# A change to a kernel

A Trainium2 kernel in raw Bass. Each change is traced through the code before it is run; then its result is given, and at the end why.

## The inputs

From the reference program:

~~~python
D_MODEL = 1024
BATCH = 1
SEQ = 512
DEPTH = 2
N_Q_HEADS = 8
N_KV_HEADS = 2
HEAD_DIM = 64
Q_GROUP = N_Q_HEADS // N_KV_HEADS
WINDOW = 128
BLOCK = 128
ROPE_THETA = 500000.0
ROT_DIM = HEAD_DIM // 4
ATTN_WIDTH = N_Q_HEADS * HEAD_DIM
KV_WIDTH = N_KV_HEADS * HEAD_DIM
NEG_INF = -1e30
CONV_WIDTH = D_MODEL // 2
CONV_K = 3
SSM_WIDTH = D_MODEL // 2
SSM_GROUP = 16
SSM_GROUPS = SSM_WIDTH // SSM_GROUP
SSM_STATE = 64
DT_MIN = 1e-3
DT_MAX = 1e-1
N_BRANCH = 3
GATE_WIDTH = N_BRANCH * D_MODEL
FFN_HIDDEN = -(-8 * D_MODEL // (3 * 256)) * 256
NORM_EPS = 1e-6
IN_SIZES = (ATTN_WIDTH, KV_WIDTH, KV_WIDTH, CONV_WIDTH, CONV_WIDTH, CONV_WIDTH, SSM_WIDTH, GATE_WIDTH)
IN_COLS = sum(IN_SIZES)
IN_SPLITS = tuple(int(v) for v in np.cumsum(IN_SIZES)[:-1])
DEPTH_2 = 1
V_DIM = 2 * HEAD_DIM
N_HEADS = D_MODEL // V_DIM
D_QK = 2 * N_HEADS * HEAD_DIM
D_V = N_HEADS * V_DIM
D_CONV = D_MODEL
CONV_WIDTH_2 = 31
D_FF = 4 * D_MODEL
N_BRANCH_2 = 2
N_MOD = 6
Q_BLOCK = 128
def setup_inputs(seed=0):
    out = dict(first_inputs(seed))
    for name, value in second_inputs(seed + 1).items():
        if name != "x":
            out[name + "_2"] = value
    return out
def setup_inputs(seed=0):
    import zlib
    import numpy as np
    out = dict(_drawn_inputs(seed))
    spreads = {}
    factors = {'ssm_a_re': 200.0,
     'lambda_q2_2': 8.0,
     'lambda_k2_2': 8.0,
     'b_gate': 4.754,
     'attn_sinks': 3.469,
     'ssm_a_im': 40.224,
     'ssm_b_re': 55.024,
     'ssm_b_im': 55.296,
     'ssm_c_re': 56.288,
     'ssm_c_im': 55.144,
     'ssm_log_dt': 44.096}
    for name, (base, spread) in spreads.items():
        noise = np.random.default_rng([zlib.crc32(name.encode()), seed]).standard_normal(out[name].shape)
        drawn = base * np.exp(spread * noise) if base else spread * noise
        out[name] = __import__('jax').numpy.asarray(drawn.astype(out[name].dtype))
    for name, factor in factors.items():
        out[name] = (out[name] * factor).astype(out[name].dtype)
    return out
~~~

## The kernel

This version passes the check below. Parts that the changes do not touch are left out, as marked.

~~~python
import concourse.bass as bass
from concourse import mybir
from contextlib import ExitStack, contextmanager
import itertools
import math
F32 = mybir.dt.float32
F32R = mybir.dt.float32r
ALU = mybir.AluOpType
ACT = mybir.ActivationFunctionType
AX = mybir.AxisListType
P = 128
T = 512
NB = T // P
D = 1024
KD = D // P
# ... lines 16 to 18 left out
SLOTS = 4
# ... lines 20 to 29 left out
ADA_W = 512
ADA_BLOCKS = 6 * 1024 // ADA_W
# ... lines 32 to 65 left out
class Count:
    def __init__(self, eng, sem, reached=0):
        self.eng, self.sem, self.base, self.k = eng, sem, 0, reached
    def done(self, ins):
        ins.then_inc(self.sem, 1)
        self.k += 1
        self.eng.wait_ge(self.sem, self.base + self.k)
# ... lines 73 to 76 left out
        for c, per in counts.items():
            c.base, c.k = start[c] + i * per, 0
        yield i
        for c, per in counts.items():
            assert c.k == per, (c.sem, c.k, per)
    for c, per in counts.items():
        c.base, c.k = 0, start[c] + n * per
def build(nc, d):
    with ExitStack() as top:
        stage = [""]
        def sb(stack, name, shape, dt=F32):
            return stack.enter_context(nc.sbuf_tensor("sb_" + stage[0] + name, shape, dt))
# ... lines 89 to 97 left out
        ident = sb(top, "ident", [P, P])
        band = sb(top, "band", [P, 2 * P])
        ones = sb(top, "ones", [P, 2])
# ... lines 101 to 107 left out
        (a_hi, a_hi_32), (a_lo, a_lo_32), (b_hi, b_hi_32), (b_lo, b_lo_32), (c_pair, c_pair_32) = (
            both_kinds(n) for n in ("a_hi", "a_lo", "b_hi", "b_lo", "c_pair"))
# ... lines 110 to 112 left out
        norm_gains = sb(top, "norm_gains", [P, 2, KD])
        ps = top.enter_context(nc.psum_tensor("ps", [P, 8, T], F32))
# ... lines 115 to 136 left out
        next_square = sem("next_square")
# ... lines 138 to 153 left out
        before = [0]
        def place(u, turn0):
            return (before[0] + u) % SLOTS, turn0 + (before[0] + u) // SLOTS
        def load_unit(sp, u, src, turn0=0):
# ... lines 158 to 164 left out
        def round_unit(act, u, turn0=0):
# ... lines 166 to 170 left out
        def rest_unit(pool, u, turn0=0):
# ... lines 172 to 177 left out
        def multiply_unit(pe, u, outs, rhs, first, last, turn0=0, only=None, ready=None, between=None,
                          tile_done=None):
# ... lines 180 to 200 left out
        def multiplied(eng, u, turn0=0):
# ... lines 202 to 206 left out
        def dve_add_squares(dve, steps, sq, before=0, turn=0):
# ... lines 208 to 212 left out
        def pe_sum(pe, sq, bank, sem_in=None, value=0, n_sq=1):
# ... lines 214 to 220 left out
        def dve_mean(dve, bank, turn, c_mean, width=NB, div=D):
# ... lines 222 to 239 left out
        def dve_rest(dve, steps, tiles, gain, h_hi, h_lo, sq, total=0):
# ... lines 241 to 285 left out
        SUM_BANK, SPREAD_BANK = 7, 6
# ... lines 287 to 353 left out
        s_exp = sem("s_exp")
# ... lines 355 to 397 left out
        mod_read = sem("mod_read")
        out_done = sem("out_done")
        gt_free = sem("gt_free")
        up_free = sem("up_free")
        th_done = sem("th_done")
        hid_hi_done = sem("hid_hi_done")
        hid_lo_done = sem("hid_lo_done")
        down_free = sem("down_free")
# ... lines 406 to 408 left out
        ada_par = sem("ada_par")
        ada_th = sem("ada_th")
        ada_step = sem("ada_step")
        ada_used = sem("ada_used")
        ada_full = sem("ada_full")
        ada_parts = sem("ada_parts")
        ada_kept = sem("ada_kept")
# ... lines 416 to 418 left out
        piece_hi, piece_used, lo_pool, lo_dve = ssm_y, ssm_y_free, arg_done, frac_done
# ... lines 420 to 425 stand in the diff
            parts, part_kept]
        in_ffn = [sem("ffn_" + n) for n in (
            'x_ready', 'row_kept', 'scaled', 'next_hi', 'next_square', 'dve_step', 'squares', 'square_sum',
# ... lines 429 to 444 left out
        def mixer1(l, loaded, rounded, following):
# ... lines 446 to 448 left out
            with ExitStack() as st:
# ... lines 450 to 499 left out
                with nc.Block(no_gpsimd_drain=True) as block:
# ... lines 501 to 551 left out
                    def _(pe):
# ... lines 553 to 639 left out
                        for gi, (name, p) in enumerate(G1):
# ... lines 641 to 673 left out
                            for i in range(n_u):
# ... lines 675 to 681 left out
                                def between():
                                    if a == 1 and i == 0:
                                        probs(0)
                                    if gi == 1 and i == 0:
                                        if l:
                                            pe_spread(pe, rstd, SPREAD_BANK, rstd_done, 0)
                                        else:
                                            pe.wait_ge(const_in, 32)
                                            pe_sum(pe, ga, SUM_BANK, square_sum, 1)
                                    if gi == 1 and i == 1 and l == 0:
                                        pe_spread(pe, rstd, SPREAD_BANK, rstd_done, 0)
# ... lines 693 to 906 left out
                    def _(dve):
# ... lines 908 to 1033 left out
                        def turns(ct):
# ... lines 1035 to 1237 left out
        def ffn1_first(l, loaded, rounded, following):
            chunks, ups, per = CHUNKS1, 4, 6
            down_at, up_at = (2, 5), (0, 1, 3, 4)
            peeled = 3
            n_rounds = (chunks - peeled - 2) // 2
            first_u = ups + (peeled - 1) * per
            ahead = 2
            total = ups + (chunks - 1) * per + 2
            last = chunks - 1
            last_u = ups + (last - 1) * per
            assert (2 * per) % SLOTS == 0 and peeled + 2 * n_rounds + 2 == chunks
            turns = 2 * per // SLOTS
# ... lines 1250 to 1253 left out
            with ExitStack() as st:
# ... lines 1255 to 1260 left out
                ada_sums = sb(st, "ada_sums", [P, ADA_BLOCKS * ADA_W])
                c_col = sb(st, "c_col", [P, 3, 8])
                b_ada = sb(st, "b_ada", [P, 4 * ADA_BLOCKS])
                of_parts = [ada[:, 0, n * T:(n + 1) * T] for n in range(3)]
                part_banks = [ps[:, 4 + n, :] for n in range(3)]
                with nc.Block(no_gpsimd_drain=True) as block:
                    @block.sync
                    def _(sp):
                        def load_up(c, u, turn0, i):
                            rows = slice(512 * (i % 2), 512 * (i % 2) + 512)
                            load_unit(sp, u, d["w_ffn_in"][l, rows, bass.ds(c * 256 + (FFN if i >= 2 else 0), 256)], turn0)
# ... lines 1272 to 1279 stand in the diff
                                    load_up(c, u + n, turn0, up_at.index(n))
                        def load_ada(block):
                            if not (isinstance(block, int) and block == 0):
                                sp.wait_ge(ada_used, block)
                            for k in range(2):
                                src = d["w_ada2"][512 * k:512 * k + 512, bass.ds(block * ADA_W, ADA_W)]
                                sp.dma_start(ada[:, k, :].rearrange("p (k n) -> p k n", k=4),
                                             src.rearrange("(k p) n -> p k n", p=P)).then_inc(ada_in[k], 16)
                        for n in range(loaded, ups):
# ... lines 1289 to 1306 stand in the diff
                            load_down(last - 1 + n % 2, last_u + ups + n, 0, n // 2)
                        for n in range(SLOTS):
                            load_unit(sp, total + n, following(n))
# ... lines 1310 to 1321 left out
                    def _(pe):
                        h = [(h_hi[:, i, :], h_lo[:, i, :]) for i in range(KD)]
                        def go_up(c, u, turn0, i):
                            b = 2 * (i // 2)
                            if i % 2 == 0 and not (isinstance(c, int) and c == 0):
                                pe.wait_ge(up_free if i else gt_free, c)
# ... lines 1328 to 1333 left out
                            def between():
                                if isinstance(c, int) and c == 0 and i == 1:
                                    pe_spread(pe, rstd, SPREAD_BANK, rstd_done, 0)
                            multiply_unit(pe, u, [ps[:, b, :], ps[:, b + 1, :]], h[4 * k:4 * k + 4], k == 0, k == 1, turn0,
                                          ready=ready, between=between)
                        def go_down(c, u, turn0, i, parity, bank=4, start=True, stop=True, tile_done=None):
                            multiply_unit(pe, u, [ps[:, bank + o, :] for o in range(4)],
                                          [(hid_hi[:, parity, k, :], hid_lo[:, parity, k, :]) for k in range(2)],
                                          start, stop, turn0, tile_done=tile_done)
                        def chunk(c, u, turn0, parity):
                            for n in range(per):
                                if n in down_at:
                                    i = down_at.index(n)
                                    if i == 0:
                                        pe.wait_ge(hid_lo_done, c)
                                    if i or not (isinstance(c, int) and c == 1):
                                        pe.wait_ge(down_free, 2 * (c - 1) + i)
                                    go_down(c - 1, u + n, turn0, i, 1 - parity)
                                else:
                                    go_up(c, u + n, turn0, up_at.index(n))
# ... lines 1354 to 1357 left out
                        for c in range(1, peeled):
                            chunk(c, ups + (c - 1) * per, 0, c % 2)
                        with pe.Fori(0, n_rounds) as i:
                            for n in range(2):
# ... lines 1362 to 1376 stand in the diff
                                c = 16 * at + NB * m
# ... lines 1378 to 1387 stand in the diff
                        go_down(last - 1, last_u + ups + 2, 0, 1, (last - 1) % 2, bank=LAST_DOWN_BANK, stop=False)
                        go_down(last, last_u + ups + 3, 0, 1, last % 2, bank=LAST_DOWN_BANK, start=False,
                                tile_done=None)
                    @block.scalar
                    def _(act):
# ... lines 1393 to 1397 left out
                        act.wait_ge(ada_par, 32)
                        act.activation(c_col[:, 1, :], c_col[:, 0, :], ACT.Tanh, scale=0.5).then_inc(ada_th, 1)
                        def gate(c, u, turn0):
# ... lines 1401 to 1403 left out
                            else:
                                act.wait_ge(gt_free, c)
                            tanh.done(act.activation(th[:, :, :], ps[:, 0:2, :], ACT.Tanh, scale=0.5))
                        def hidden(c, parity):
                            act.wait_ge(up_free, c + 1)
                            hid.done(act.activation(hid_hi[:, parity, :, :], act_in[:, :, :], ACT.Copy))
                        def chunk(c, u, turn0, parity):
                            for n in range(per):
                                round_unit(act, u + n + ahead, turn0)
                                if n == up_at[1]:
                                    gate(c, u + n, turn0)
                            hidden(c, parity)
# ... lines 1416 to 1426 left out
                        with rounds(act, n_rounds, {tanh: 2, hid: 2}) as i:
                            for n in range(2):
                                chunk(2 * i + (peeled + n), first_u + n * per, i * turns, (peeled + n) % 2)
                        chunk(last - 1, last_u - per, 0, (last - 1) % 2)
                        for n in range(ups):
# ... lines 1432 to 1441 stand in the diff
                        act_next(act, range(4), next_gain, a_hi, [b_hi_32[:, kt, :] for kt in range(4)], lambda kt: act.wait_ge(down_free, 2 * last - 1))
                        round_unit(act, total + 2)
                    @block.vector
                    def _(dve):
# ... lines 1446 to 1455 left out
                        def add_ada(block):
                            out = ada_sums[:, bass.ds(block * ADA_W, ADA_W)]
                            for kt in range(KD):
                                if kt % 4 == 0:
                                    dve.wait_ge(ada_in[kt // 4], 16 * block + 16)
                                src, w = ada[:, kt // 4, ADA_W * (kt % 4):ADA_W * (kt % 4) + ADA_W], c_col[:, 2, kt:kt + 1]
                                if kt == 0:
                                    ada_steps.done(ts(out, src, w, None, ALU.mult))
                                else:
                                    (au if kt == KD - 1 else ada_steps).done(stt(out, src, w, out, ALU.mult, ALU.add))
                        def gated(c):
                            dve.wait_ge(th_done, c + 1)
                            gf.done(stt(act_in[:, :, :], th[:, :, :], 1.0, ps[:, 0:2, :], ALU.add, ALU.mult))
# ... lines 1469 to 1471 left out
                        def hidden_rest(c, parity):
                            dve.wait_ge(hid_hi_done, c + 1)
                            hl.done(tt(hid_lo[:, parity, :, :], act_in[:, :, :], hid_hi[:, parity, :, :].bitcast(F32),
                                       ALU.subtract))
                        def add_down(u, turn0, i):
# ... lines 1477 to 1486 stand in the diff
                                    raised(c, u + n, turn0)
                                    hidden_rest(c, parity)
                        rstd_row = row[:, :].unsqueeze(1).to_broadcast([P, 2, T])
                        nd = Count(dve, normed)
# ... lines 1491 to 1497 stand in the diff
                        Count(dve, scaled).done(tt(ps[:, 0:2, :], ps[:, 0:2, :], rstd_row, ALU.mult))
                        dve_normed(dve, nd, range(4, KD), gain, sq)
                        gated(0)
                        dve_normed_rest(dve, range(0, 4), len(rest), sq, h_hi, h_lo)
                        multiplied(dve, 3)
                        step.done(tt(ps[:, 2:4, :], ps[:, 2:4, :], rstd_row, ALU.mult))
# ... lines 1504 to 1521 stand in the diff
                        for at in (0, 16, 32):
                            dst, b, src = mod[:, at:at + 16], b_ada[:, at:at + 16], ps[:, 7, at:at + 16]
                            (Count(dve, mod_read) if at == 32 else step).done(
                                tt(dst.rearrange("p (g m) -> p g m", m=NB), src.rearrange("p (m g) -> p g m", m=NB),
# ... lines 1526 to 1530 left out
        def ffn1_last(l, loaded, rounded, following):
            chunks, plain = CHUNKS1, 2
            mixes = chunks - plain
            pieces, products = 9, 7
# ... lines 1535 to 1540 left out
            tail = pieces * mixes
            total = tail + 2
            first_u = 4
# ... lines 1544 to 1556 left out
            with ExitStack() as st:
                hid = sb(st, "f_hid", [P, 2, 2, 4, 256], F32R)
                th = sb(st, "f_th", [P, 4, 256])
                act_in = sb(st, "f_act_in", [P, 4, 256])
                kept_sums = sb(st, "f_kept", [P, 4, T])
# ... lines 1562 to 1567 stand in the diff
                    return t.rearrange("p (t c) -> p t c", c=P)
                def quarter(k, m):
# ... lines 1570 to 1576 left out
                with nc.Block(no_gpsimd_drain=True) as block:
                    @block.sync
                    def _(sp):
# ... lines 1580 to 1598 left out
                        for n, name in enumerate(("norm_final", "pre_norm1")):
                            sp.dma_start(norm_gains[:, n, :], d["par2"][:, P2[name][0]:P2[name][1]]).then_inc(ada_par, 16)
# ... lines 1601 to 1644 left out
                    def _(pe):
# ... lines 1646 to 1654 left out
                        bank = {M1: 0, M2: 0, M4: 1, M6: 2, M7: 2, M5: 3, M3: 3}
                        def go_up(c, u, i):
                            b = 2 * (i // 2)
                            if i % 2 == 0 and c:
                                pe.wait_ge(up_free if i else gt_free, c)
# ... lines 1660 to 1665 left out
                            def between():
                                if c == 0 and i == 1:
                                    pe_spread(pe, rstd, SPREAD_BANK, rstd_done, 0)
# ... lines 1669 to 1710 left out
                        pe.wait_ge(hid_lo_done, 1)
# ... lines 1712 to 1714 left out
                        pe.wait_ge(down_free, 1)
                        multiply_unit(pe, 9, downs, first_hid, True, True)
                        for r in range(mixes):
                            last = r == mixes - 1
                            if r == 0:
                                pe.wait_ge(gt_free, 2)
                            else:
                                pe.wait_ge(up_free, 2 * r + 1)
# ... lines 1723 to 1728 left out
                            pe.wait_ge(hid_lo_done, 2 * r + 2)
                            pe.wait_ge(down_free, 2 * r + 2)
                            down(piece(r, D0), r + 1, 2 * r, True, True)
                            pe.wait_ge(up_free, 2 * r + 2)
# ... lines 1733 to 1738 left out
                            if not last:
                                pe.wait_ge(down_free, 2 * r + 3)
# ... lines 1741 to 1743 left out
                            if last:
                                pe.wait_ge(down_free, 2 * r + 3)
                                down(piece(r, D1), r + 1, 2 * r + 1, True, False)
                        pe.wait_ge(hid_lo_done, 2 * mixes + 2)
# ... lines 1748 to 1753 stand in the diff
                        for n in range(rounded, SLOTS):
                            round_unit(act, n)
# ... lines 1756 to 1758 left out
                        def round_to(n):
                            while pieces_rounded[0] < min(n, total):
                                p = pieces_rounded[0]
                                r = min(p // pieces, mixes)
                                s = w_slot(p)
                                if p < SLOTS:
                                    multiplied(act, unit_of(s))
                                else:
                                    act.wait_ge(piece_used, p - SLOTS + 1)
                                j = None if r == mixes else (last_order if r == mixes - 1 else order)[p % pieces]
                                if j in (None, D0, D1):
                                    n_down = 2 * r + (p - tail if j is None else int(j == D1))
                                    act.wait_ge(d_in[n_down % 2], 16 * (n_down // 2 + 1))
                                    act.activation(w_hi[:, s, :], raw_d[:, n_down % 2, :], ACT.Copy).then_inc(piece_hi, 1)
                                else:
                                    if j in (M1, M7):
                                        act.wait_ge(pair_in[0], 32 * (r + 1))
                                    if j in (M4, M2):
                                        act.wait_ge(pair_in[1], 32 * (r + 1))
                                    needs = {M5: 1, M6: 2, M7: 3, M3: 4}
                                    if j in needs:
                                        act.wait_ge(s_made, 4 * r + needs[j])
                                    act.activation(by_tile(w_hi[:, s, :]), source[j], ACT.Copy).then_inc(piece_hi, 1)
                                pieces_rounded[0] += 1
                        def gate(c, u):
# ... lines 1784 to 1786 left out
                            else:
                                act.wait_ge(gt_free, c)
                            tanh.done(act.activation(whole(th[:, :, :]), ps[:, 0:2, :], ACT.Tanh, scale=0.5))
                        def hidden(c):
                            act.wait_ge(up_free, c + 1)
                            hid_done.done(act.activation(hid_of(0, c), act_in[:, :, :], ACT.Copy))
                        def gate_part(r, banks_of, value):
                            act.wait_ge(mixed, 7 * r + value)
                            tanh.done(act.activation(th[:, banks_of, :], ps[:, banks_of, 0:256], ACT.Tanh, scale=0.5))
# ... lines 1796 to 1810 stand in the diff
                        multiplied(act, 2)
                        act_normed(act, range(0, 4), sq, h_hi)
# ... lines 1813 to 1820 left out
                        for k in (1, 0):
                            act.activation(t_hi[:, 4 * k:4 * k + 4, :], t_all[:, 4 * k:4 * k + 4, :], ACT.Copy).then_inc(t_round, 1)
                        round_unit(act, 8)
                        round_unit(act, 9)
                        round_to(2)
                        hidden(1)
                        for r in range(mixes):
# ... lines 1828 to 1847 stand in the diff
                        tt, ts, stt = dve.tensor_tensor, dve.tensor_scalar, dve.scalar_tensor_tensor
                        cm = Count(dve, mean_done)
# ... lines 1850 to 1857 left out
                        def gated(c):
                            dve.wait_ge(th_done, c + 1)
                            gf.done(stt(whole(act_in[:, :, :]), whole(th[:, :, :]), 1.0, ps[:, 0:2, :], ALU.add, ALU.mult))
# ... lines 1861 to 1876 left out
                        def rest_down(p, n_down):
                            dve.wait_ge(piece_hi, p + 1)
                            s = w_slot(p)
                            ld.done(tt(w_lo[:, s, :], raw_d[:, n_down % 2, :], w_hi[:, s, :].bitcast(F32), ALU.subtract))
# ... lines 1881 to 1887 left out
                            sm.done(tt(quarter(0, 1), quarter(0, 0), quarter(0, 1), ALU.subtract))
                        def t_remainder(n, k):
# ... lines 1890 to 1895 stand in the diff
                        dve_normed(dve, nd, range(0, 4), gain, sq)
# ... lines 1897 to 1920 left out
                        for r in range(mixes):
# ... lines 1922 to 1945 left out
                            mx.done(tt(ps[:, 1, :], u3, ps[:, 1, :], ALU.add))
# ... lines 1947 to 1966 stand in the diff
                            else:
# ... lines 1968 to 1976 stand in the diff
            n_super = FF2 // 512
            mixes = n_super - 1
            pieces, products, per_down = 11, 7, 4
            M1, M4, M2, D0A, D0B, M6, M5, M7, D1A, M3, D1B = range(pieces)
            lo_of = {M1: 1, M4: 2, M2: 3, M6: 4, M5: 5, M7: 6, M3: 7, D0A: 1, D0B: 2, D1A: 3, D1B: 4}
            tail = pieces * mixes
            total = tail + per_down
            sq, sums = c_pair_32, a_hi_32
# ... lines 1985 to 1988 left out
            scale = ffn_gains
# ... lines 1990 to 2071 left out
            def tensor(pe):
# ... lines 2073 to 2080 left out
                bank = {M1: 0, M2: 0, M4: 1, M6: 2, M7: 2, M5: 3, M3: 3}
# ... lines 2082 to 2163 left out
            def scalar(act):
                pieces_rounded = [0]
                def round_to(n):
                    while pieces_rounded[0] < min(n, total):
                        p = pieces_rounded[0]
                        r, j = divmod(p, pieces)
                        s = w_slot(p)
                        if p < SLOTS:
                            multiplied(act, p)
                        else:
                            act.wait_ge(piece_used, p - SLOTS + 1)
                        if p >= tail or j in (D0A, D0B, D1A, D1B):
                            n_down = down_number(p)
                            act.wait_ge(d_in[n_down % 2], 16 * (n_down // 2 + 1))
                            act.activation(w_hi[:, s, :], raw_d[:, n_down % 2, :], ACT.Copy).then_inc(piece_hi, 1)
                        else:
                            if j in (M1, M7):
                                act.wait_ge(pair_in[0], 32 * (r + 1))
                            if j in (M4, M2):
                                act.wait_ge(pair_in[1], 32 * (r + 1))
                            needs = {M5: 1, M6: 2, M7: 3, M3: 4}
                            if j in needs:
                                act.wait_ge(s_made, 4 * r + needs[j])
                            act.activation(by_tile(w_hi[:, s, :]), source[j], ACT.Copy).then_inc(piece_hi, 1)
                        pieces_rounded[0] += 1
# ... lines 2189 to 2225 left out
            def vector(dve):
# ... lines 2227 to 2240 left out
                def rest_down(p):
                    dve.wait_ge(piece_hi, p + 1)
                    s = w_slot(p)
                    ld.done(tt(w_lo[:, s, :], raw_d[:, down_number(p) % 2, :], w_hi[:, s, :].bitcast(F32), ALU.subtract))
# ... lines 2245 to 2277 left out
                for r in range(mixes):
# ... lines 2279 to 2293 left out
                    dve.wait_ge(piece_used, pieces * r + M5 + 1)
                    mx.done(tt(u5, u2, by_half(3), ALU.add))
                    dve.wait_ge(piece_used, pieces * r + M7 + 1)
# ... lines 2297 to 2302 left out
                    dve.wait_ge(piece_used, pieces * r + M3 + 1)
# ... lines 2304 to 2316 left out
                for kt in range(4):
                    if kt < 3:
                        dve.wait_ge(down_tile, kt + 1)
                    else:
                        dve.wait_ge(piece_used, total)
# ... lines 2322 to 2367 left out
        HEAD_BANK = [4, 6, 4, 6, 5, 7, 4, 6]
        KEEP_AT = {(LN_AT, 1): (0, SUM_BANK), (LN_AT + 1, 3): (1, SUM_BANK), (CV3 - 2, 3): (2, 4), (CV3 - 1, 3): (3, 5)}
        def mixer2(st, loaded, rounded, following):
# ... lines 2371 to 2375 left out
            small = sb(st, "m_small", [P, 88])
# ... lines 2377 to 2391 left out
            gain1, gain_post, neg_lam, head_gain, lam_t = (small[:, 0:8], small[:, 8:16], small[:, 16:17],
                                                           small[:, 17:18], small[:, 18:22])
# ... lines 2394 to 2399 stand in the diff
            ON_POOL = (5, 6, 7)
            MEANS_BANK, FIRST_ROW, SECOND_ROW = 5, SPREAD_BANK, 4
# ... lines 2402 to 2407 left out
            of_parts = [sq[:, 7, :], sq[:, 0, :], k[:, 0, :], k[:, 1, :]]
# ... lines 2409 to 2442 left out
            def gpsimd(pool):
# ... lines 2444 to 2480 left out
                for n in range(2):
                    root = rstd[:, NB * n:NB * n + NB]
                    pool.wait_ge(mean_done, 5 + n)
                    pool.tensor_tensor(root, root, neg_half[:, 0:NB], ALU.pow).then_inc(rstd_done, 1)
                pool.wait_ge(x_back, 16)
                for kt in range(KD):
# ... lines 2487 to 2495 left out
                    if kt < ON_POOL[0]:
# ... lines 2497 to 2506 stand in the diff
                def scores(i):
                    hd, n = ITEMS2[i]
# ... lines 2509 to 2560 left out
                def spread_head(hd):
                    pe.wait_ge(rstd_kept, 1 + hd // 4)
                    bank = HEAD_BANK[hd]
# ... lines 2564 to 2578 left out
                def strip(n, w, src, start, stop):
# ... lines 2580 to 2674 left out
            def scalar(act):
# ... lines 2676 to 2717 left out
                for gi, (name, p) in enumerate(G2):
# ... lines 2719 to 2743 left out
                    if gi == LN_AT + 1:
                        for kt in range(KD):
                            act.wait_ge(centred, kt + 1)
                            act.activation(sq[:, kt, :], conv[:, kt, :], ACT.Square).then_inc(squares, 1)
                    for half in range(HALVES):
                        if (gi, half) in KEEP_AT:
                            n, bank = KEEP_AT[gi, half]
# ... lines 2751 to 2753 left out
                            act.activation(of_parts[n], ps[:, bank, :], ACT.Copy).then_inc(part_kept, 1)
# ... lines 2755 to 2770 left out
                    if name == "wo" and p == 3:
                        act.wait_ge(xy_done, 7)
                        act.activation(conv[:, 6, :], src[:, 0, :], ACT.Square).then_inc(squares, 1)
                        step.done(act.activation(att[:, 6, :], src[:, 0, :], ACT.Identity, scale=gain_post[:, 6:7], bias=0.0))
                    full(act, gi)
                    if name == "ua":
                        if p:
                            act.wait_ge(glu_done, p)
                        act.activation(glu_a, src, ACT.Copy).then_inc(done, 1)
                    elif name == "ub":
                        act.activation(glu_b, src, ACT.Tanh, scale=0.5).then_inc(done, 1)
                    elif name in ("q", "k"):
                        if name == "q" and p == 0:
                            act.wait_ge(glu_done, 4)
                        if name == "q":
                            act.activation(q[:, two, :], src, ACT.Copy, scale=HD ** -0.5).then_inc(done, 1)
                        else:
                            act.activation(k[:, two, :], src, ACT.Copy).then_inc(done, 1)
                    elif name == "v":
                        if p == 2:
                            act.wait_ge(conv_done, 2 * KD)
                        act.activation(vT[:, two, :], src, ACT.Copy).then_inc(done, 1)
# ... lines 2793 to 2797 left out
                    elif name == "wo" and p == 3:
                        act.wait_ge(xy_done, 8)
                        act.activation(conv[:, 7, :], src[:, 1, :], ACT.Square).then_inc(squares, 1)
                        act.activation(att[:, 7, :], src[:, 1, :], ACT.Identity, scale=gain_post[:, 7:8], bias=0.0)\
                            .then_inc(done, 1)
                    elif name == "wo":
                        for o in range(2):
                            act.wait_ge(xy_done, 2 * p + o + 1)
                            act.activation(conv[:, 2 * p + o, :], src[:, o, :], ACT.Square).then_inc(squares, 1)
# ... lines 2807 to 2829 left out
                act.activation(kept, ps[:, SUM_BANK, :], ACT.Copy).then_inc(part_kept, 1)
                round_unit(act, UNITS2 + AHEAD)
                act.wait_ge(y_scaled, 3)
                act.activation(first_row, ps[:, FIRST_ROW, :], ACT.Copy).then_inc(row_copied, 1)
# ... lines 2834 to 2842 left out
                        keep_h(kt - 1)
                keep_h(KD - 1)
# ... lines 2845 to 2850 stand in the diff
                step.done(tt(gain1, gain1, norm_gains[:, 0, :], ALU.mult))
# ... lines 2852 to 3231 left out
        np.broadcast_to(lambdas, (P, 256))], axis=1)
    ins = {"xT": f["x"][0].T, "par1": np.stack(par1), "par2": par2, "const": _consts(),
           "bT": bT.reshape(DEPTH, P, 2, 4, P), "cT": cT.reshape(DEPTH, P, 2, 4, P),
           "bS": bS.reshape(DEPTH, P, 2, 4 * P),
           "gains": np.concatenate([_cols(f[n][l]) for n in ("norm_mix", "norm_ffn") for l in range(DEPTH)], axis=1)}
    for n in ("w_in", "w_attn_o", "w_conv_o", "w_ssm_glu", "w_ssm_o", "w_mix_o", "w_ffn_in", "w_ffn_out"):
        ins[n] = f[n]
# ... lines 3239 to 3256 left out
~~~

## The check

Each version is built for the chip and then run in the instruction-level simulator with its race detector on. The run must end, and the outputs must be finite and agree with the reference within bounds. A version can fail by a data race, a semaphore race, a deadlock, NaN or inf, wrong values, a read of memory that it has not written, or a refusal by the build. The simulator fills memory that was never written with NaN and refuses most reads of bytes that still belong to an earlier tile. The race detector takes semaphore waits and drains, with what follows from them, as order. Queue order serves between TensorE's matmuls and transposes, except in the row-tile case below; on another engine it does not order a compute instruction's write after an earlier compute instruction's read, whatever the distance. It also counts as data races, when nothing orders them, two engines on one PSUM bank and 32-partition quadrant, reads included; two matmuls from different row tiles of one tiling mode into one bank and quadrant; and two Pool instructions in which different Q7 cores both read or both write the same 16 partitions, the cores being counted from each operand's start partition. A wait on an engine's compute instruction covers its earlier compute instructions. Most reads of SBUF or PSUM bytes last written under another tensor's name are refused, padding included.

## Change 1, to the kernel above

~~~diff
--- before.py
+++ after.py
@@ -420,6 +420,7 @@
         pair_in = [trig_done, turns_done]
         d_in = [gelu_in, gelu_th]
         h_kept = kdup
+        gains_squared, strips, picks_made = mod_read, ada_kept, s_exp
         in_mixer = [
             x_ready, row_kept, scaled, next_hi, next_square, dve_step, squares, square_sum, sums_done,
             mean_done, rstd_done, spread, normed, h_hi_done, h_lo_done, x_done, x_done_odd, pair_scaled,
@@ -1272,8 +1273,10 @@
                         def load_down(c, u, turn0, i):
                             cols = slice(512 * i, 512 * i + 512)
                             load_unit(sp, u, d["w_ffn_out"][l, bass.ds(c * 256, 256), cols], turn0)
-                        def load_chunk(c, u, turn0):
+                        def load_chunk(c, u, turn0, ada_block, ada_at=4):
                             for n in range(per):
+                                if n == ada_at:
+                                    load_ada(ada_block)
                                 if n in down_at:
                                     load_down(c - 1, u + n, turn0, down_at.index(n))
                                 else:
@@ -1289,18 +1292,16 @@
                             load_up(0, n, 0, n)
                         sp.dma_start(c_col[:, 0, :], d["par2"][:, P2["c"][0]:P2["c"][1]]).then_inc(ada_par, 16)
                         sp.dma_start(b_ada[:, :], d["par2"][:, P2["b_ada"][0]:P2["b_ada"][1]]).then_inc(ada_par, 16)
-                        load_ada(0)
+                        load_chunk(1, ups, 0, 0, ada_at=2)
                         load_ada(1)
-                        for c in range(1, peeled):
-                            load_chunk(c, ups + (c - 1) * per, 0)
-                            load_ada(c + 1)
+                        load_chunk(2, ups + per, 0, 2)
                         with sp.Fori(0, n_rounds) as i:
                             for n in range(2):
-                                load_chunk(2 * i + (peeled + n), first_u + n * per, i * turns)
-                                load_ada(2 * i + (peeled + 1 + n))
-                        load_chunk(last - 1, last_u - per, 0)
-                        load_ada(last)
+                                load_chunk(2 * i + (peeled + n), first_u + n * per, i * turns, 2 * i + (peeled + n))
+                        load_chunk(last - 1, last_u - per, 0, last - 1)
                         for n in range(ups):
+                            if n == 2:
+                                load_ada(last)
                             load_up(last, last_u + n, 0, n)
                         load_ada(last + 1)
                         for n in range(4):
@@ -1362,15 +1363,18 @@
                                 chunk(2 * i + (peeled + n), first_u + n * per, i * turns, (peeled + n) % 2)
                         chunk(last - 1, last_u - per, 0, (last - 1) % 2)
                         for n in range(ups):
-                            if n == ups - 1:
-                                pe.wait_ge(down_free, 2 * (last - 1))
-                                pe.wait_ge(ada_used, ADA_BLOCKS)
-                                for b in range(ADA_BLOCKS):
-                                    g = slice(32 * (b % 4), 32 * (b % 4) + 32)
-                                    ins = pe.matmul(ps[g, 4 + b // 4, :], ones[:, 0:1].to_broadcast([P, 32]),
-                                                    ada_sums[:, b * T:(b + 1) * T], start=True, stop=True)
-                                ins.then_inc(ada_parts, 1)
                             go_up(last, last_u + n, 0, n)
+                            pe.wait_ge(down_free, 2 * (last - 1))
+                            pe.wait_ge(ada_used, ADA_BLOCKS)
+                            for b in range(ADA_BLOCKS):
+                                g = slice(32 * (b % 4), 32 * (b % 4) + 32)
+                                ins = pe.matmul(ps[g, 4 + b // 4, :], ones[:, 0:1].to_broadcast([P, 32]),
+                                                ada_sums[:, b * T:(b + 1) * T], start=True, stop=True)
+                            ins.then_inc(ada_parts, 1)
+                        pe.wait_ge(hid_lo_done, last)
+                        pe.wait_ge(gt_free, last + 1)
+                        pe.wait_ge(up_free, last + 1)
+                        go_down(last - 1, last_u + ups, 0, 0, (last - 1) % 2, bank=0, stop=False)
                         pe.wait_ge(ada_kept, 3)
                         for at, part in enumerate(of_parts):
                             for m in range(NB):
@@ -1378,10 +1382,6 @@
                                 ins = pe.matmul(ps[:, 7, c:c + NB], part[:, m * P:(m + 1) * P], ident[:, 0:P:32],
                                                 start=True, stop=True)
                         ins.then_inc(ada_full, 1)
-                        pe.wait_ge(hid_lo_done, last)
-                        pe.wait_ge(gt_free, last + 1)
-                        pe.wait_ge(up_free, last + 1)
-                        go_down(last - 1, last_u + ups, 0, 0, (last - 1) % 2, bank=0, stop=False)
                         pe.wait_ge(hid_lo_done, last + 1)
                         go_down(last, last_u + ups + 1, 0, 0, last % 2, bank=0, start=False)
                         pe.wait_ge(mod_read, 1)
@@ -1432,10 +1432,9 @@
                             round_unit(act, last_u + n + ahead)
                             if n == 1:
                                 gate(last, last_u + n, 0)
-                            if n == ups - 1:
-                                act.wait_ge(ada_parts, 1)
-                                for part, bank in zip(of_parts, part_banks):
-                                    act.activation(part, bank, ACT.Copy).then_inc(ada_kept, 1)
+                        act.wait_ge(ada_parts, 1)
+                        for part, bank in zip(of_parts, part_banks):
+                            act.activation(part, bank, ACT.Copy).then_inc(ada_kept, 1)
                         hidden(last, last % 2)
                         for n in range(last_u + ups + ahead, total + 2):
                             round_unit(act, n)
@@ -1477,10 +1476,12 @@
                             multiplied(dve, u, turn0)
                             out = x[:, 4 * i:4 * i + 4, :]
                             df.done(tt(out, out, ps[:, 4:8, :], ALU.add))
-                        def chunk(c, u, turn0, parity):
+                        def chunk(c, u, turn0, parity, between=None):
                             for n in range(per):
                                 if n in down_at:
                                     add_down(u + n, turn0, down_at.index(n))
+                                    if between is not None and n == down_at[0]:
+                                        between(c)
                                 elif n == up_at[1]:
                                     gated(c)
                                 elif n == up_at[-1]:
@@ -1491,7 +1492,6 @@
                         dve.wait_ge(ada_th, 1)
                         step.done(stt(c_col[:, 1, :], c_col[:, 1, :], 1.0, c_col[:, 0, :], ALU.add, ALU.mult))
                         step.done(ts(c_col[:, 2, :], c_col[:, 1, :], 0.5, None, ALU.mult))
-                        add_ada(0)
                         dve.wait_ge(row_kept, 1)
                         dve_normed(dve, nd, range(0, 4), gain, sq)
                         multiplied(dve, 1)
@@ -1504,18 +1504,18 @@
                         raised(0, 3, 0)
                         dve_normed_rest(dve, range(4, KD), len(rest), sq, h_hi, h_lo)
                         hidden_rest(0, 0)
-                        add_ada(1)
+                        add_ada(0)
                         for c in range(1, peeled):
-                            chunk(c, ups + (c - 1) * per, 0, c % 2)
-                            add_ada(c + 1)
+                            chunk(c, ups + (c - 1) * per, 0, c % 2, between=add_ada if c == 2 else None)
+                            add_ada(2 * c - 1)
                         with rounds(dve, n_rounds, {uf: 2, hl: 2, df: 4, gf: 2, ada_steps: 2 * (KD - 1), au: 2}) as i:
                             for n in range(2):
                                 chunk(2 * i + (peeled + n), first_u + n * per, i * turns, (peeled + n) % 2)
                                 add_ada(2 * i + (peeled + 1 + n))
                         chunk(last - 1, last_u - per, 0, (last - 1) % 2)
                         add_ada(last)
+                        gated(last)
                         add_ada(last + 1)
-                        gated(last)
                         raised(last, last_u + 3, 0)
                         hidden_rest(last, last % 2)
                         dve.wait_ge(ada_full, 1)
@@ -1562,6 +1562,7 @@
                 sums_w = sb(st, "f_sums_w", [P, 2, UNIT])
                 raw_d = sb(st, "f_raw_d", [P, 2, UNIT])
                 row = sb(st, "f_row", [P, T])
+                g_squared = sb(st, "f_g_squared", [P, KD])
                 m1, u2, u3, u5 = (kept_sums[:, i, :] for i in range(4))
                 one, two = sums_w[:, 0, :], sums_w[:, 1, :]
                 def by_tile(t):
@@ -1748,6 +1749,14 @@
                         pe.wait_ge(up_free, 2 * mixes + 2)
                         down(tail, chunks - 1, 2 * mixes, True, True, first_bank=0)
                         down(tail + 1, chunks - 1, 2 * mixes + 1, False, True, tile_done=down_tile)
+                        pe.wait_ge(gains_squared, 1)
+                        for kt in range(KD):
+                            pe.wait_ge(next_square, kt + 1)
+                            for n, w in enumerate((ones[:, 0:1], g_squared[:, kt:kt + 1])):
+                                strip = 2 * (kt % 2) + n
+                                ins = pe.matmul(ps[32 * strip:32 * strip + 32, 0, :], w.to_broadcast([P, 32]), a_hi_32[:, kt, :],
+                                                start=kt < 2, stop=kt >= KD - 2)
+                        ins.then_inc(strips, 1)
                     @block.scalar
                     def _(act):
                         act_rest(act, rest, gain, h_hi, sq, lambda kt: act.wait_ge(x_ready, rest.index(kt) + 1))
@@ -1796,15 +1805,13 @@
                         def hidden_part(r, banks_of, value):
                             act.wait_ge(up_free, value)
                             hid_done.done(act.activation(hid_of(0, r + plain)[:, banks_of, :], act_in[:, banks_of, :], ACT.Copy))
-                        def both_squares(tiles):
+                        def squares_of_x(tiles):
                             for kt in tiles:
                                 if kt < 4:
                                     act.wait_ge(down_free, 2 * mixes + 2)
                                 else:
                                     act.wait_ge(tile_added, kt - 3)
                                 act.activation(a_hi_32[:, kt, :], x[:, kt, :], ACT.Square).then_inc(next_square, 1)
-                                act.activation(a_lo_32[:, kt, :], x[:, kt, :], ACT.Square, scale=norm_gains[:, 0, kt:kt + 1])\
-                                    .then_inc(next_square, 1)
                         act_keep_row(act, row[:, :])
                         gate(0, 1)
                         round_unit(act, SLOTS)
@@ -1828,20 +1835,23 @@
                             round_to(pieces * r + 4)
                             act.wait_ge(piece_used, pieces * r + 1)
                             act.activation(m1, ps[:, 0, :], ACT.Copy).then_inc(m1_kept, 1)
-                            round_to(pieces * r + 11)
+                            round_to(min(pieces * r + 11, tail + 1))
                             gate_part(r, slice(0, 3), C21)
                             hidden_part(r, slice(0, 3), 2 * r + 3)
-                            round_to(pieces * r + 13)
+                            round_to(min(pieces * r + 13, tail + 1))
                             gate_part(r, slice(3, 4), C12)
                             hidden_part(r, slice(3, 4), 2 * r + 4)
+                        round_to(total)
                         act.wait_ge(ada_par, 32)
                         for n in range(2):
                             act.wait_ge(piece_used, total - SLOTS + n + 1)
                             round_unit(act, units + n)
-                        both_squares(range(4))
+                        squares_of_x(range(4))
                         act.wait_ge(piece_used, total - SLOTS + 3)
                         round_unit(act, units + 2)
-                        both_squares(range(4, KD))
+                        squares_of_x(range(4, KD))
+                        act.wait_ge(strips, 1)
+                        act.activation(a_lo_32[:, 0, :], ps[:, 0, :], ACT.Copy)
                     @block.vector
                     def _(dve):
                         step = Count(dve, dve_step)
@@ -1890,6 +1900,8 @@
                             both = slice(4 * k, 4 * k + 4)
                             dve.wait_ge(t_round, n)
                             remainder.done(tt(t_lo[:, both, :], t_all[:, both, :], t_hi[:, both, :].bitcast(F32), ALU.subtract))
+                        dve.wait_ge(ada_par, 32)
+                        Count(dve, gains_squared).done(tt(g_squared[:, :], norm_gains[:, 0, :], norm_gains[:, 0, :], ALU.mult))
                         rstd_row = row[:, :].unsqueeze(1).to_broadcast([P, 2, T])
                         nd = Count(dve, normed)
                         dve.wait_ge(row_kept, 1)
@@ -1947,20 +1959,14 @@
                             part(r, slice(0, 3), 2 * r + 3)
                             hidden_rest(r + 2, 2 * r + 3, slice(0, 3))
                             if last:
-                                for n in range(2):
-                                    rest_down(tail + n, 2 * mixes + n)
+                                rest_down(tail, 2 * mixes)
                             dve.wait_ge(piece_used, piece(r, M3) + 1)
                             mx.done(tt(ps[:, 3, :], u5, ps[:, 3, :], ALU.add))
                             part(r, slice(3, 4), 2 * r + 4)
                         hidden_rest(chunks - 1, 2 * mixes + 2, slice(3, 4))
+                        rest_down(tail + 1, 2 * mixes + 1)
                         dve.wait_ge(piece_used, tail + 1)
                         add_down(0, 0)
-                        def add_squares(kt):
-                            for n, sums in enumerate((a_hi_32, a_lo_32)):
-                                dve.wait_ge(next_square, 2 * kt + n + 1)
-                                step.done(tt(sums[:, 0, :], sums[:, 0, :], sums[:, kt, :], ALU.add))
-                        for kt in range(1, 4):
-                            add_squares(kt)
                         for kt in range(4, KD):
                             if kt < KD - 1:
                                 dve.wait_ge(down_tile, kt - 3)
@@ -1968,9 +1974,6 @@
                                 dve.wait_ge(piece_used, total)
                             Count(dve, tile_added, kt - 4).done(
                                 tt(x[:, kt, :], x[:, kt, :], ps[:, LAST_DOWN_BANK + kt - 4, :], ALU.add))
-                            if kt > 4:
-                                add_squares(kt - 1)
-                        add_squares(KD - 1)
                 phase_end(ffn_sems, all_sems[all_sems.index(lag_full):all_sems.index(trig_done) + 1], [gelu_in, gelu_th])
                 return units
         def ffn2(hid, act_in, sums_w, raw_d, spare):
@@ -2394,6 +2397,7 @@
             stat = [small[:, 24 + 16 * b:40 + 16 * b] for b in range(2)]
             in_range = small[:, 56:88]
             picks, x_squares = small[:, 56:59], lam_t
+            strip_picks = small[:, 60:62]
             weights = vtok[:, 0, 0:32 * KD].rearrange("p (k m) -> p k m", k=KD)
             kept, first_row = pt[:, 0, :], pt[:, 1, :]
             y_weighted = k[:, 2, :]
@@ -2497,10 +2501,10 @@
                         pool.wait_ge(y_scaled, kt + 1)
                     pool.tensor_tensor(x[:, kt, :], x[:, kt, :], q[:, kt, :], ALU.add).then_inc(x_renewed, 1)
             def tensor(pe):
-                for v, sums in enumerate((a_hi_32, a_lo_32)):
-                    for n in range(NB):
-                        ins = pe.matmul(ps[:, SUM_BANK, NB * v + n:NB * v + n + 1], sums[:, 0, n * P:(n + 1) * P],
-                                        ones[:, 0:1], start=True, stop=True)
+                pe.wait_ge(picks_made, 1)
+                for n in range(NB):
+                    ins = pe.matmul(ps[:, SUM_BANK, n:NB + n + 1:NB], a_lo_32[:, 0, n * P:(n + 1) * P], strip_picks,
+                                    start=True, stop=True)
                 ins.then_inc(sums_done, 1)
                 pe_spread(pe, rstd[:, NB:2 * NB], SPREAD_BANK, rstd_done, 0)
                 h = [(h_hi[:, i, :], h_lo[:, i, :]) for i in range(KD)]
@@ -2845,6 +2849,7 @@
             def vector(dve):
                 step = Count(dve, dve_step)
                 tt, ts, stt = dve.tensor_tensor, dve.tensor_scalar, dve.scalar_tensor_tensor
+                Count(dve, picks_made).done(tt(strip_picks, ident[:, 0:P:32][:, 0:2], ident[:, 0:P:32][:, 2:4], ALU.add))
                 step.done(dve.tensor_reduce(pick, ident[:, 0:P:32], AX.X, ALU.add))
                 step.done(ts(pick, pick, 1.0 / D, None, ALU.mult))
                 step.done(stt(gain1, mod[:, 8:16], 1.0, norm_gains[:, 1, :], ALU.add, ALU.mult))
~~~

### Trace

1. The hunks, in order.
   - Names: `gains_squared, strips, picks_made` alias `mod_read`, `ada_kept`, `s_exp`.
   - `ffn1_first` SP: `load_ada` moves inside `load_chunk` (block 1 apart), and `load_ada(last)` is placed among the last `load_up` calls.
   - `ffn1_first` PE: the ada column sums (banks 4 to 6, `ada_used`, `ada_parts`) move after `go_up`, and the first tail `go_down` moves before the `ada_kept` matmuls.
   - `ffn1_first` ACT: the copies of the parts move out of the loop.
   - `ffn1_first` DVE: `add_ada` calls shift, and `gated(last)` goes before `add_ada(last + 1)`.
   - `ffn1_last`: new `g_squared` [128, 8], new PE strips in bank 0, one square per tile on ACT, a later `rest_down(tail + 1)`, and no `add_squares`.
   - `mixer2`: `strip_picks` in `small[:, 60:62]`, and sums read from `a_lo_32[:, 0, :]`.

2. Constants. FFN_HIDDEN is 2816, so with chunks of 256 `chunks` is 11 and `last` is 10 (11 = 3 + 2·3 + 2 satisfies the assert with `n_rounds` 3). `ADA_BLOCKS` is 6144 / 512 = 12, blocks 0 to 11.

3. Does SP still load every ada block once, in order? `load_chunk(1, ..., 0, ada_at=2)` gives 0, then 1, then chunk 2 gives 2. The rounds give `2 * i + (peeled + n)`, that is 3 to 8. Chunk 9 gives 9, the `n == 2` trip gives 10, and the last call gives 11. DVE adds 0, 1 (after chunk 1), 2 (inside chunk 2), 3, then 4 to 9 in the rounds, 10 and 11. The two lists agree.

4. Can the early interleaving stall? `add_ada(2)` runs in DVE's chunk 2 after n = 2. Its load sits at n = 4 of `load_chunk(2)`, behind units 10 to 13. Their slots held 6 to 9; ACT rounds unit 9 during chunk 1 (`round_unit(act, u + n + ahead)`), and PE consumes those units in chunk 1. `load_ada(2)` also needs `ada_used` 2, given by `add_ada(1)` after chunk 1. In the rounds, `add_ada(4)` follows chunk 3 and its load is at n = 4 of chunk 4, behind units whose slots held chunk 3's last four. Nothing circular appears here. The slot waits themselves are left out, so this rests on the four-slot arithmetic.

5. The PE tail. The indentation matters: `for n in range(ups):` is at 24 columns, `go_up(last, last_u + n, 0, n)` at 28, and the added `pe.wait_ge(down_free, 2 * (last - 1))`, `pe.wait_ge(ada_used, ADA_BLOCKS)`, the block loop and `ins.then_inc(ada_parts, 1)` are also at 28. The following `pe.wait_ge(hid_lo_done, last)` is at 24. The old guard `if n == ups - 1:` is gone. So these lines run on every trip, the first included.

6. Run trip n = 0. PE issues `go_up(10, last_u, 0, 0)`: the first half (k = 0) of banks 0 and 1. It then waits for `down_free >= 18`, which DVE's chunk 9 gives (two additions for each of chunks 1 to 9, downs 0 to 8). Next it waits for `ada_used >= 12`, so it needs `add_ada(11)`. Unit `last_u + 1`, the second half of banks 0 and 1, comes only on trip n = 1.

7. Who gives the twelfth `ada_used`? DVE's order is now `chunk(last - 1, ...)`, `add_ada(last)`, `gated(last)`, `add_ada(last + 1)`. `add_ada(10)` gives 11. Then `gated(10)` begins with `dve.wait_ge(th_done, c + 1)`, that is `th_done >= 11`. No other printed `add_ada` call can give block 11.

8. Who gives `th_done` 11? ACT's loop does `if n == 1: gate(last, last_u + n, 0)`, and its tanh reads `ps[:, 0:2, :]`. The first lines of `gate` are left out. It is handed `u = last_u + 1`, and it reads banks whose accumulation ends in that unit (`k == 1` is passed as `last`). A correct gate must await that multiplication; without such a wait the read would be unordered with PE. The unseen line is presumably `multiplied(act, u, turn0)`.

9. The cycle: PE, before trip 1, waits for `ada_used` 12. DVE, before `add_ada(11)`, waits for `th_done` 11. ACT, before that tanh, waits for unit `last_u + 1`, which PE has not issued. In the old order `add_ada(last + 1)` preceded `gated(last)`, and the wait stood on the last trip, after units 0 to 2, so nothing closed the loop.

10. Could another engine break it? SP's `load_ada(11)` needs `ada_used` 11, which `add_ada(10)` supplies, so data for block 11 can arrive; DVE still does not reach the instructions that consume it. The engines are independent instruction streams joined only by semaphores, as the Trainium skill's architecture overview states, so a waiting stream does not skip ahead.

11. Remaining tail: were it to proceed, `ada_parts` would rise four times while ACT waits for 1 and copies banks 4 to 6, so later trips would rewrite banks that ACT reads. That lies behind the stall.

12. `ffn1_last` strips: column tiles at 0, 32, 64, 96 in bank 0. `start=kt < 2` opens each strip once (kt 0 opens strips 0 and 1, kt 1 opens 2 and 3), and the Trainium skill's PSUM page limits the clearing to the quadrants written. ACT squares tiles 0 to 3 only after `down_free` reaches `2 * mixes + 2`, so bank 0 has been read. `g_squared` is written by DVE before PE's wait on `gains_squared`.

13. `mixer2`: `n:NB + n + 1:NB` gives columns n and n + 4, two for the [128, 2] operand. `strip_picks` adds identity columns 0 and 64, and 32 and 96, matching plain strips 0 and 2 and weighted strips 1 and 3. The resets of the aliased semaphores are left out.

14. Weighing. The in-loop `ada_used` wait stops PE on the first trip of the last chunk on every schedule, ahead of the repeated `ada_parts` and everything in later phases. The one unseen link is the gate's wait on its unit, which its argument and the banks it reads require. The forecast is a deadlock.

Verdict before the run: it deadlocks (chance of passing: 3 in 100).

### Result

The version deadlocked.

~~~text
DeadlockException: Deadlock detected!
simulate(): machine quiescent with 53 timeline(s) still parked — deadlock:
  core 0 I-4558: parked on SemWait { wait: SyncWait { sync_type: semaphore, id: 110, ant_name: Some("lo_done2"), wait_mode: sem_ge_imm, wait_value: Some(33), wait_reg: None }, receive_overhead_ns: 0 }
  core 0 I-4690: parked on SemWait { wait: SyncWait { sync_type: semaphore, id: 106, ant_name: Some("hi_done2"), wait_mode: sem_ge_imm, wait_value: Some(33), wait_reg: None }, receive_overhead_ns: 35 }
  core 0 I-5665: parked on SemWait { wait: SyncWait { sync_type: semaphore, id: 229, ant_name: Some("ada_used"), wait_mode: sem_ge_imm, wait_value: Some(12), wait_reg: None }, receive_overhead_ns: 29 }
[cut]
~~~

## Trying a fix

Steps 5 to 9 found this fault: the line parked on `ada_used` with `wait_value` 12 fits PE's wait inside `for n in range(ups):`. The column sums must run once, after the fourth `go_up`; dedenting supplies that and keeps `gated(last)` before `add_ada(last + 1)`.

~~~diff
--- before.py
+++ after.py
@@ -1365,11 +1365,11 @@
                         for n in range(ups):
                             go_up(last, last_u + n, 0, n)
-                            pe.wait_ge(down_free, 2 * (last - 1))
-                            pe.wait_ge(ada_used, ADA_BLOCKS)
-                            for b in range(ADA_BLOCKS):
-                                g = slice(32 * (b % 4), 32 * (b % 4) + 32)
-                                ins = pe.matmul(ps[g, 4 + b // 4, :], ones[:, 0:1].to_broadcast([P, 32]),
-                                                ada_sums[:, b * T:(b + 1) * T], start=True, stop=True)
-                            ins.then_inc(ada_parts, 1)
+                        pe.wait_ge(down_free, 2 * (last - 1))
+                        pe.wait_ge(ada_used, ADA_BLOCKS)
+                        for b in range(ADA_BLOCKS):
+                            g = slice(32 * (b % 4), 32 * (b % 4) + 32)
+                            ins = pe.matmul(ps[g, 4 + b // 4, :], ones[:, 0:1].to_broadcast([P, 32]),
+                                            ada_sums[:, b * T:(b + 1) * T], start=True, stop=True)
+                        ins.then_inc(ada_parts, 1)
                         pe.wait_ge(hid_lo_done, last)
                         pe.wait_ge(gt_free, last + 1)
~~~

PE now issues all four up units before it waits, so the tanh, `gated(10)` and `add_ada(11)` can follow and raise `ada_used` to 12. `ada_parts` rises once, before ACT copies banks 4 to 6. SP's last ada load needs only `ada_used` 11, from `add_ada(10)`. The remaining risk lies behind the stall: left-out resets of the aliased semaphores, and the early `ada_par` wait on DVE in `ffn1_last`. A pass is likely. Chance of passing: 85 in 100.

The patched version passed the check.

The pass confirms that this version ends, free of deadlock and races in the simulator; it was not run on a chip. The patch cures the fault and gives up no part of the change, since the sums still follow `go_up`. To avoid the cycle, the sums need not wait for the fourth `go_up`, as was said before the run: it is enough that their wait comes after the second, which issues unit `last_u + 1`. Putting `add_ada(last + 1)` back before `gated(last)` would not suffice: `ada_parts` would still rise on every trip. The feared resets and the early `ada_par` wait caused no failure in this run.

## Why change 1 failed

A wait must not stand in front of an instruction that its own last increment needs. This follows from the code's waits: the Trainium skill's architecture overview has the engines run their own streams and meet only through semaphores, so a chip would hang too (not run). Before the change, two things protected these lines: the guard `n == ups - 1`, and `add_ada(last + 1)` standing before `gated(last)`.

The trace in hindsight. The forecast of a deadlock was right. Steps 5 to 9 decided it: the indentation, then the three-engine cycle. Step 8 rests on left-out lines of `gate`, called "presumably" there. Step 4 rests on unseen slot waits and step 13 on unseen resets; the patched version keeps those parts, and its pass shows no failure there. Step 11's second fault, `ada_parts` rising four times, is absent from the patched version, where the increment comes once, after the loop.

To carry over. When a guarded block with a wait loses its guard, check by indentation on which trip the wait is first met. Then follow its last increment back through every engine that it depends on, also those whose order the change left alone, as with ACT's `gate` here, to see whether it needs an instruction behind the wait.
